# A change to a kernel

A Trainium2 kernel in raw Bass. Each change is traced through the code before it is run; then its result is given, and at the end why.

## The inputs

From the reference program:

~~~python
D_MODEL = 1024
BATCH = 1
SEQ = 256
DEPTH = 2
DEC_BATCH = 8
DEC_SEQ = 1
PAST_LEN = 1024
PAGE_SIZE = 128
N_A_LAYERS = DEPTH // 2
N_B_LAYERS = DEPTH - N_A_LAYERS
RET_HEADS = D_MODEL // 256
RET_DK = D_MODEL // RET_HEADS
RET_DV = 2 * RET_DK
RET_CHUNK = 128
ROPE_BASE = 10000.0
FOX_HEADS = D_MODEL // 64
FOX_HD = 64
Q_BLOCK = 128
N_GROUPS = 4
EXPERTS_PER_GROUP = 8
N_EXPERTS = N_GROUPS * EXPERTS_PER_GROUP
TOP_K_INNER = 2
D_EXPERT = D_MODEL // 4
EPS = 1e-6
NEG_INF = -1e30
kernel_name = 'yoco_retnet_fox_hmoe_step'
~~~

The reference program's inputs, by name, type and shape:

~~~text
x_prompt: float32 [1, 256, 1024]
x_sample: float32 [8, 1, 1024]
c_prompt: float32 [1, 1024]
c_sample: float32 [8, 1024]
state_ret: float32 [1, 8, 4, 256, 512]
cache_k: float32 [80, 128, 16, 64]
cache_v: float32 [80, 128, 16, 64]
cache_logf: float32 [80, 128, 16]
page_table: int32 [8, 8]
w_mod: float32 [2, 1024, 6144]
b_mod: float32 [2, 6144]
g_mix: float32 [2, 1024]
g_ffn: float32 [2, 1024]
w_ret_in: float32 [1, 1024, 6144]
w_ret_out: float32 [1, 2048, 1024]
g_kv: float32 [1024]
w_kvmod: float32 [1024, 2048]
b_kvmod: float32 [2048]
w_kv: float32 [1024, 2048]
w_f: float32 [1024, 16]
b_f: float32 [16]
w_fq: float32 [1, 1024, 1024]
w_fo: float32 [1, 1024, 1024]
w_rg: float32 [2, 1024, 4]
w_re: float32 [2, 1024, 32]
w_e_gate: float32 [2, 1024, 8192]
w_e_up: float32 [2, 1024, 8192]
w_e_down: float32 [2, 8192, 1024]
g_final: float32 [1024]
~~~

## The kernel

This version passes the check below. Parts that the changes do not touch are left out, as marked.

~~~python
from contextlib import ExitStack
import numpy as np
import concourse.bass as bass
from concourse import mybir
F32 = mybir.dt.float32
I32 = mybir.dt.int32
ALU = mybir.AluOpType
ACT = mybir.ActivationFunctionType
AX = mybir.AxisListType.X
ds = bass.ds
P = 128
D = 1024
KT = D // P
TP, NS = 256, 8
T = TP + NS
NC = 1 + NS
RH, RK, RV = 4, 256, 512
RVT = RH * RV // P
FH, HD = 16, 64
# ... lines 20 to 22 left out
NG, EG = 4, 8
NE = NG * EG
FF = D // 4
EPS = 1e-6
# ... lines 27 to 34 stand in the diff
SLOTS = S_MOE1 + 3 * NE
GAMMA = [1.0 - 2.0 ** (-5.0 - h) for h in range(RH)]
CONST = {}
# ... lines 38 to 47 stand in the diff
SH1, SC1, GT1, SH2, SC2, GT2 = range(6)
class Turns:
    def __init__(self):
        self.count = [0] * 8
        self.at = {}
    def add(self, key, bank):
        self.at[key] = (bank, self.count[bank], 0)
        self.count[bank] += 1
    def loop(self, steps, jobs):
        first = list(self.count)
        per = [sum(b == bank for _, b in jobs) for bank in range(8)]
        for key, bank in jobs:
            self.at[key] = (bank, self.count[bank], per[bank])
            self.count[bank] += 1
        self.count = [f + steps * n for f, n in zip(first, per)]
L = [0, 1, 2, 3]
X0, X1, X2, M = 4, 5, 6, 7
def plan_turns():
# ... lines 66 to 102 left out
    for n in range(4):
        for m in range(2):
            t.add(("rout", n, m), L[(2 * n + m) % 4])
    def moe(l):
# ... lines 107 to 120 stand in the diff
    t.add("logfT", X2)
    t.add("F", X0)
# ... lines 123 to 158 left out
class Steps:
    def __init__(self, eng, sem):
        self.eng, self.sem, self.n, self.offset = eng, sem, 0, None
    def step(self, ins):
        ins.then_inc(self.sem, 1)
        self.n += 1
    def wait(self):
        self.eng.wait_ge(self.sem, self.n if self.offset is None else self.offset + self.n)
# ... lines 167 to 172 left out
def build(nc, consts, x_in, c_in, vecs, wsmall, wstream, kcache, vcache, lfcache, ptable, state,
# ... lines 174 to 176 left out
    with ctx:
        def sb(name, shape, dt=F32):
# ... lines 179 to 189 stand in the diff
        cs = sb("cs", [P, KT, NC])
        ring = sb("ring", [P, R, SW])
        mod = [sb(f"mod{l}", [P, 48, NC]) for l in range(2)]
        kvmod = sb("kvmod", [P, 16, NC])
        coef = sb("coef", [P, KT, NC])
        coef2 = sb("coef2", [P, KT, NC])
        root = sb("root", [P, T])
        rstd = sb("rstd", [P, T])
# ... lines 198 to 204 stand in the diff
                self.at = start
            def take(self, *shape, rows=P):
                n = int(np.prod(shape))
                a = arena[0:rows, self.at:self.at + n]
                self.at += n
                assert self.at <= arena_cols, self.at
                if len(shape) == 2:
                    a = a.rearrange("p (a b) -> p a b", a=shape[0])
                if len(shape) == 3:
                    a = a.rearrange("p (a b c) -> p a b c", a=shape[0], b=shape[1])
                return a
# ... lines 216 to 231 left out
        past_pre = gsil.rearrange("p a b -> p (a b)")[:, NS * NPG * FH:2 * NS * NPG * FH] \
            .rearrange("p (b g h) -> p b g h", b=NS, g=NPG)
# ... lines 234 to 251 stand in the diff
        fk = fx.take(KT, T)
        fo = n2
        fv = fx.take(2, D)
# ... lines 255 to 302 left out
        drained = [sem(f"drained{i}") for i in range(8)]
# ... lines 304 to 307 left out
        slot_in = [sem(f"slot_in{r}") for r in range(R)]
        slot_used = sem("slot_used")
# ... lines 310 to 312 left out
        state_read = sem("state_read")
        k_in = [sem(f"k_in{r}") for r in range(4)]
# ... lines 315 to 322 stand in the diff
        h_ready = sem("h_ready")
        x_ready = sem("x_ready")
        o_squared = sem("o_squared")
# ... lines 326 to 335 stand in the diff
        one_ready = sem("one_ready")
        pE_ready = sem("pE_ready")
        lf_stored = sem("lf_stored")
# ... lines 339 to 354 left out
        stored = sem("stored")
        def c_(name, rows=P):
            a, n = CONST[name]
            return cst[0:rows, a:a + n]
        ident, ones = c_("ident"), c_("ones")
# ... lines 360 to 363 left out
        def slot(n, rows=KT):
            return ring[:, n % R, :].rearrange("p (k c) -> p k c", k=rows)
        def turn(key, it=None):
            b, first, per = at[key]
            return b, first if it is None or per == 0 else it * per + first
        def result(eng, key, it=None):
            b, n = turn(key, it)
            eng.wait_ge(filled[b], n + 1)
            return bank[b]
        def free(key):
            return drained[at[key][0]]
        def moved(eng, key, it=None):
            b, n = turn(key, it)
            eng.wait_ge(drained[b], n + 1)
        def bc(ap, shape):
            return ap.to_broadcast(shape)
        block = ctx.enter_context(nc.Block())
        @block.sync
        def _(sp):
            sp.dma_start(cst[:], consts).then_inc(consts_in, 16)
            sp.dma_start(vec[:], vecs).then_inc(consts_in, 16)
            sp.dma_start(wsm[:], wsmall).then_inc(consts_in, 16)
            sp.dma_start(cs[:], c_in).then_inc(consts_in, 16)
# ... lines 387 to 400 stand in the diff
            pool.wait_ge(ids_in, 16)
            with pool.Fori(0, NPAGES) as j:
                page = pool.value_load(page_ids[0:1, ds(j, 1)], min_val=0, max_val=kcache.shape[0] - 1)
                pool.dma_start(past_lf.rearrange("p b g h -> p (b g) h")[:, ds(j, 1), :].rearrange("p a h -> p (a h)"),
                               lfcache[ds(page, 1)].rearrange("a p h -> p (a h)")).then_inc(lf_in, 16)
# ... lines 406 to 409 left out
            for u in range(NS * RH):
                moved(pool, ("vb", u))
                pool.dma_start(ss_out[state_of(u)], st[:, u % 4, :, :]).then_inc(state_out[u % 4], 16)
                nxt = u + 3
                if 4 <= nxt < NS * RH:
                    pool.wait_ge(state_out[nxt % 4], 16 * (nxt // 4))
# ... lines 416 to 420 left out
                    pool.dma_start(st[:, nxt % 4, :, :], state[state_of(nxt)]).then_inc(state_in[nxt % 4], 16)
            def page_of(j):
                return pool.value_load(page_ids[0:1, ds(j, 1)], min_val=0, max_val=kcache.shape[0] - 1)
            def load_page(ring_, cache, sems, r, page):
                pool.dma_start(ring_[:, r, :], cache[ds(page, 1)].rearrange("a p n -> p (a n)")).then_inc(sems[r], 16)
# ... lines 426 to 428 left out
            pool.wait_ge(sp_stored, 16 * RH)
            for j in range(4):
# ... lines 431 to 449 stand in the diff
                load_page(kpg, kcache, k_in, j % 4, page)
            def values_of(b, j, tag=None, it=None):
# ... lines 452 to 459 left out
            with pool.Fori(0, NS - 1) as it:
                b = it + 1
                for j in range(NPG):
# ... lines 463 to 466 left out
                        values_of(it, 4 + j)
                    else:
# ... lines 469 to 475 stand in the diff
        def _(pe):
            first_of_slot = [False]
            def mm(out, w, rhs, start, stop, done=None):
                ins = nc.tensor.matmul(out, w, rhs, start=start, stop=stop, skip_group_check=True)
                if first_of_slot[0]:
                    ins.then_inc(slot_used, 1)
                    first_of_slot[0] = False
                elif done is not None:
                    ins.then_inc(done, 1)
            def turned(out, rows, n, waits, done=None):
# ... lines 486 to 491 left out
            def take_slot(n, it=None, laps=1):
                if it is None:
                    pe.wait_ge(slot_in[n % R], 16 * (n // R + 1))
                else:
                    pe.wait_ge(slot_in[n % R], it * (16 * laps) + 16 * (n // R + 1))
                first_of_slot[0] = n > 0
            def begin(key, it=None):
                b, n = turn(key, it)
                if it is not None or n > 0:
                    pe.wait_ge(drained[b], n)
                return bank[b], filled[b]
# ... lines 503 to 507 left out
            def columns(key, n, m, src, it=None, k0=0, kn=KT):
                w = slot(n)
                ps, full = begin(key, it)
                for k in range(KT):
                    mm(ps[:, 0:T], w[:, k, m * P:(m + 1) * P], src[:, k, :], k == 0, k == KT - 1,
                       full if k == KT - 1 else None)
# ... lines 514 to 668 left out
            for n in range(4):
                outs = []
# ... lines 671 to 688 left out
            def moe(l, base):
                rms(1 + 2 * l)
                pe.wait_ge(h_ready, 2 + 3 * l)
# ... lines 692 to 697 left out
                for c in range(3):
                    n = min(P, T - c * P)
# ... lines 700 to 738 stand in the diff
            ps, full = begin("flogit")
            for k in range(KT):
                mm(ps[0:FH, 0:T], w_f[:, k, :], n2[:, k, :], k == 0, k == KT - 1, full if k == KT - 1 else None)
# ... lines 742 to 755 left out
                    nc.tensor.matmul(ps[0:FH, 0:TP], lf_tok[:, 0, :], c_("upto"), start=True, stop=False,
                                     skip_group_check=True)
                    nc.tensor.matmul(ps[0:FH, P:TP], lf_tok[:, 1, :], c_("upto")[:, 0:P], start=False, stop=True,
                                     skip_group_check=True).then_inc(full, 1)
                values("fv", "fvs", S_KV + 4 + i, n2, i)
            pe.wait_ge(h_ready, 4)
# ... lines 762 to 791 left out
            def window(tag, b, it=None):
# ... lines 793 to 804 left out
                def head_scores(hh):
# ... lines 806 to 809 left out
                    rows = slice(64 * hh, 64 * hh + 64)
                    ps, full = begin(("ps", hh, tag), it)
                    for c in range(2):
                        cols = slice(0, P) if c == 0 else slice(P, 3 * P)
                        keys = slice(0, (c + 1) * P)
# ... lines 815 to 824 left out
                def head_values(hh):
# ... lines 826 to 829 left out
                    rows = slice(64 * hh, 64 * hh + 64)
# ... lines 831 to 878 left out
        def _(act):
            def copy(out, in_, scale=None):
                if scale is None:
                    return nc.scalar.activation(out, in_, ACT.Copy)
                return nc.scalar.activation(out, in_, ACT.Copy, scale=scale)
            act.wait_ge(consts_in, 64)
            nc.scalar.activation(cs[:], cs[:], ACT.Silu).then_inc(cond_ready, 1)
            eps = c_("eps")
# ... lines 887 to 920 left out
            def scale_state(u):
                act.wait_ge(state_in[u % 4], 16 * (u // 4 + 1))
                copy(st[:, u % 4, :, :], st[:, u % 4, :, :], GAMMA[u // NS]).then_inc(state_scaled, 1)
            for i in range(8):
# ... lines 925 to 931 left out
                if i % 2:
                    ps = result(act, ("os", i // 2))
                    copy(osb[0:NS, :], ps[0:NS, :]).then_inc(free(("os", i // 2)), 1)
# ... lines 935 to 945 left out
            def moe(l):
# ... lines 947 to 966 stand in the diff
            nc.scalar.activation(fz[:, 2, :], fz[:, 1, :], ACT.Exp).then_inc(f_exp, 1)
            act.wait_ge(f_exp, 1)
            nc.scalar.activation(fz[:, 3, :], fz[:, 2, :], ACT.Ln, bias=1.0).then_inc(f_exp, 1)
            for i in range(4):
                for m in range(2):
                    ps = result(act, ("fk", i, m))
                    copy(fk[:, 2 * i + m, :], ps[:, 0:T]).then_inc(free(("fk", i, m)), 1)
            act.wait_ge(logf_ready, 1)
            act.dma_start(lf_out, fz[:, 1, :]).then_inc(lf_stored, 16)
            moved(act, ("fk", 3, 0))
            moved(act, ("fk", 3, 1))
            act.dma_start(k_out, fk).then_inc(stored, 16)
            for i in range(4):
                for c in range(2):
                    ps = result(act, ("fv", i, c))
                    copy(fv[:, c, i * 256:(i + 1) * 256], ps[:, 0:256]).then_inc(free(("fv", i, c)), 1)
            moved(act, ("fv", 3, 0))
            moved(act, ("fv", 3, 1))
            act.dma_start(vp_out, fv).then_inc(stored, 16)
# ... lines 986 to 988 left out
            for i in range(4):
                for m in range(2):
                    ps = result(act, ("fq", i, m))
                    copy(fq[:, 2 * i + m, :], ps[:, 0:T], HD ** -0.5).then_inc(free(("fq", i, m)), 1)
# ... lines 993 to 999 left out
            def window(tag, b, it=None):
                if tag != "last":
# ... lines 1002 to 1013 left out
                    for hh in range(2):
                        rows = slice(64 * hh, 64 * hh + 64)
# ... lines 1016 to 1041 left out
        def _(dve):
            own_steps = Steps(dve, dve_steps)
            step, wait = own_steps.step, own_steps.wait
            tt, stt, tsc = nc.vector.tensor_tensor, nc.vector.scalar_tensor_tensor, nc.vector.tensor_scalar
# ... lines 1046 to 1140 left out
            for hd in range(RH):
# ... lines 1142 to 1144 left out
                wait()
                step(tt(oret[:, tiles, :], oret[:, tiles, :], bc(rot[:, hd:hd + 1, :], [P, 4, T]), ALU.mult))
                wait()
                tt(oret[:, tiles, :], oret[:, tiles, :], gsil[:, tiles, :], ALU.mult).then_inc(o_ready, 1)
            def residual(name, gate):
                for n in range(4):
                    for m in range(2):
# ... lines 1152 to 1154 left out
                        tt(ms[:, t, :], ps[:, TP:T], gate[:, t, 1:NC], ALU.mult).then_inc(free((name, n, m)), 1)
                moved(dve, (name, 3, 0))
                moved(dve, (name, 3, 1))
                tt(x[:, :, TP:T], x[:, :, TP:T], ms[:], ALU.add).then_inc(x_ready, 1)
            residual("rout", mod[0][:, 8 * GT1:8 * GT1 + 8, :])
            add_bias("kvmod", kvmod[:], 16, V_BKV)
            def first_max(v, most, is_max, weight, first, best):
                n = v.shape[2]
                step(nc.vector.tensor_reduce(best[0], v, AX, ALU.max))
                wait()
                step(tt(is_max, v, bc(best[0].unsqueeze(2), [P, 3, n]), ALU.is_equal))
                wait()
                step(tt(weight, is_max, bc(first.unsqueeze(1), [P, 3, n]), ALU.mult))
                wait()
                step(nc.vector.tensor_reduce(best[1], weight, AX, ALU.max))
                wait()
                step(tt(most, weight, bc(best[1].unsqueeze(2), [P, 3, n]), ALU.is_equal))
                wait()
# ... lines 1173 to 1181 stand in the diff
                moved(dve, ("logitsT", l))
                grp = lg[:, :, 0:NG]
                le = lg[:, :, NG:36]
                group = r4[:, 3, :, :]
# ... lines 1186 to 1190 left out
                wait()
                sel = r8[:, 0, :, :]
                step(nc.vector.tensor_reduce(sel, le4, AX, ALU.add))
                wait()
                one, two = r8[:, 3, :, :], r8[:, 7, :, :]
                first_max(sel, one, r8[:, 1, :, :], r8[:, 2, :, :], c_("first8"), (r1[:, 2, :], r1[:, 3, :]))
                step(stt(r8[:, 4, :, :], one, NEG, sel, ALU.mult, ALU.add))
                wait()
# ... lines 1199 to 1204 stand in the diff
                step(stt(r1[:, 1, :], r1[:, 7, :], 1.0, r1[:, 0, :], ALU.add, ALU.mult))
                wait()
# ... lines 1207 to 1247 stand in the diff
            normalise(2)
            modulate(n2, coef, G_KV, kvmod, 0, 1)
            modulate(h, coef2, G_MIX1, mod[1], SH1, SC1)
            ps = result(dve, "flogit")
            tsc(fz[:, 0, :], ps[0:FH, 0:T], vec[0:FH, V_BF:V_BF + 1], None, ALU.add).then_inc(free("flogit"), 1)
            moved(dve, "flogit")
            stt(fz[:, 1, :], fz[:, 0, :], -1.0, fz[:, 0, :], ALU.mult, ALU.min).then_inc(f_neg, 1)
            dve.wait_ge(f_exp, 2)
            stt(fz[:, 1, :], fz[:, 0, :], 0.0, fz[:, 3, :], ALU.min, ALU.subtract).then_inc(logf_ready, 1)
            dve.wait_ge(logf_ready, 1)
            tt(lf_diag, bc(ident[0:FH, 0:FH].unsqueeze(1), [FH, NS, FH]),
               bc(fz[:, 1, TP:T].unsqueeze(2), [FH, NS, FH]), ALU.mult).then_inc(diag_ready, 1)
# ... lines 1260 to 1392 left out
            tt(h[:], xn[:], bc(gain[G_FINAL].unsqueeze(2), [P, KT, T]), ALU.mult).then_inc(h_ready, 1)
def constants():
    c = np.zeros((P, N_CONST), np.float32)
    def put(name, value):
        a, n = CONST[name]
        c[:, a:a + n] = value
# ... lines 1399 to 1417 left out
    future = np.where(i[None, :] <= i[:, None], 0.0, NEG)
    put("causal", np.concatenate([future, np.zeros((P, P)), future], 1))
    c[0:FH, CONST["negeye"][0]:CONST["negeye"][0] + FH] = -np.eye(FH)
# ... lines 1421 to 1445 stand in the diff
           w_mod, b_mod, g_mix, g_ffn, w_ret_in, w_ret_out, g_kv, w_kvmod, b_kvmod, w_kv, w_f, b_f,
           w_fq, w_fo, w_rg, w_re, w_e_gate, w_e_up, w_e_down, g_final):
# ... lines 1448 to 1461 left out
    ins = {
        "consts": constants(),
        "x_in": features(np.concatenate([a["x_prompt"][0], a["x_sample"][:, 0]])),
        "c_in": features(np.concatenate([a["c_prompt"], a["c_sample"]])),
        "vecs": vectors,
        "wsmall": np.concatenate(small, 1),
# ... lines 1468 to 1475 left out
    outs = {
# ... lines 1477 to 1484 left out
        args.append(nc.dram_tensor(name, v.shape, mybir.dt.from_np(v.dtype), kind="ExternalInput").ap())
    for name, shape in outs.items():
        args.append(nc.dram_tensor(name, shape, F32, kind="ExternalOutput").ap())
# ... lines 1488 to 1494 left out
    sp = r["sp_out"].transpose(0, 2, 1, 3).reshape(1, 1, RH, RK, RV)
    ss = r["ss_out"].transpose(0, 2, 1, 3).reshape(1, NS, RH, RK, RV)
    return (y[None, :TP], y[TP:, None], sp, ss, k[None, :TP], vp, lf[None, :TP], k[TP:, None], vs, lf[TP:, None])
~~~

## The check

Each version is built for the chip and then run in the instruction-level simulator with its race detector on. The run must end, and the outputs must be finite and agree with the reference within bounds. A version can fail by a data race, a semaphore race, a deadlock, NaN or inf, wrong values, a read of memory that it has not written, or a refusal by the build. The simulator fills memory that was never written with NaN and refuses most reads of bytes that still belong to an earlier tile. The race detector takes semaphore waits and drains, with what follows from them, as order. Queue order serves between TensorE's matmuls and transposes, except in the row-tile case below; on another engine it does not order a compute instruction's write after an earlier compute instruction's read, whatever the distance. It also counts as data races, when nothing orders them, two engines on one PSUM bank and 32-partition quadrant, reads included; two matmuls from different row tiles of one tiling mode into one bank and quadrant; and two Pool instructions in which different Q7 cores both read or both write the same 16 partitions, the cores being counted from each operand's start partition. A wait on an engine's compute instruction covers its earlier compute instructions. Most reads of SBUF or PSUM bytes last written under another tensor's name are refused, padding included.

## Change 1, to the kernel above

~~~diff
--- before.py
+++ after.py
@@ -27,8 +27,16 @@
 NEG = -1e30
 R = 6
 SW = 2048
+PICKS = 2 * T
+WIN = 128
+XW = PICKS // (WIN + 1)
+NW = NE + XW
+PC = -(-PICKS // P)
+PROWS = [min(P, PICKS - c * P) for c in range(PC)]
+TROWS = [min(P, T - c * P) for c in range(3)]
+XS = 3 * XW
 S_MOD0, S_RET, S_RO, S_MOE0 = 0, 24, 72, 88
-S_KV = S_MOE0 + 3 * NE
+S_KV = S_MOE0 + 3 * NE + XS
 S_FQ = S_KV + 8
 S_FO = S_FQ + 4
 S_MOE1 = S_FO + 4
@@ -38,10 +46,14 @@
 _at = 0
 for _name, _n in (("ident", P), ("ones", P), ("half0", P), ("half1", P), ("cosq", T), ("sinq", T),
                   ("cosk", T), ("sink", T), ("decay", RH * TP), ("kdec", 2 * RH), ("upto", TP),
-                  ("causal", 3 * P), ("negeye", FH), ("eps", 1), ("first4", NG), ("first8", EG)):
+                  ("causal", 3 * P), ("negeye", FH), ("eps", 1), ("first4", NG), ("first8", EG),
+                  ("place", PICKS), ("before", 2 * NE), ("back", 4 * NE)):
     CONST[_name] = (_at, _n)
     _at += _n
 N_CONST = _at
+GU_SLOT = [6 * (e // 2) + 2 * (e % 2) for e in range(NE)]
+DN_SLOT = [6 * (e // 2) + 4 + e % 2 for e in range(NE)]
+GU_LAST, DN_LAST = GU_SLOT[-1], DN_SLOT[-1]
 V_BMOD, V_BKV, V_GAIN, V_BF = 0, 96, 112, 160
 N_VEC = 161
 G_MIX0, G_MIX1, G_FFN0, G_FFN1, G_KV, G_FINAL = range(6)
@@ -107,14 +119,20 @@
         t.add(("rms", 1 + 2 * l), X0)
         t.add(("logits", l), X1)
         t.add(("logitsT", l), X1)
-        t.add(("gatesT", l), X2)
-        jobs = []
-        for pr in range(2):
-            for e in range(2):
-                jobs += [(("G", l, pr, e, m), L[m]) for m in range(2)]
-                jobs += [(("U", l, pr, e, m), L[2 + m]) for m in range(2)]
-            jobs += [(("D", l, pr, k), (X0, X1, X2, M)[k % 4]) for k in range(KT)]
-        t.loop(8, jobs)
+        t.add(("count", l), X2)
+        for c in range(3):
+            for i in range(2):
+                t.add(("ht", l, c, i), L[(2 * c + i) % 4])
+        t.add(("place", l), X0)
+        for k in range(KT):
+            for i in range(2):
+                t.add(("sorted", l, k, i), (2 * k + i) % 8)
+        t.loop(NW // 2, [(("GU", l, 0), L[0]), (("GU", l, 1), L[1]), (("aT", l, 0), L[2]), (("aT", l, 1), L[3])] +
+               [(("Y", l, e, i), (X0, X1, X2, M)[2 * e + i]) for e in range(2) for i in range(2)])
+        for c in range(PC):
+            t.add(("gT", l, c), L[c % 4])
+        for k in range(KT):
+            t.add(("sum", l, k), (X0, X1, X2, M)[k % 4])
     moe(0)
     t.add(("rms", 2), X0)
     t.add("flogit", X1)
@@ -179,11 +197,13 @@
             return ctx.enter_context(nc.sbuf_tensor(name, shape, dt))
         def sem(name):
             return ctx.enter_context(nc.semaphore(name))
-        gates_dram = nc.dram_tensor("gates_scratch", (2, NE, T), F32, kind="Internal").ap()
+        y_rows = nc.dram_tensor("y_rows", (PICKS + WIN, D), F32, kind="Internal").ap()
         cst = sb("cst", [P, N_CONST])
         vec = sb("vec", [P, N_VEC])
         wsm = sb("wsm", [P, KT * FH + 2 * KT * 36])
         page_ids = sb("page_ids", [1, NPAGES], I32)
+        start_ids = sb("start_ids", [1, NW + 2], I32)
+        extra_ids = sb("extra_ids", [1, 2 * XW], I32)
         x = sb("x", [P, KT, T])
         xn = sb("xn", [P, KT, T])
         h = sb("h", [P, KT, T])
@@ -198,7 +218,7 @@
         ms = sb("ms", [P, KT, NS])
         past_F = sb("past_F", [P, NS, NPG * FH])
         past_tot = sb("past_tot", [P, NS * FH])
-        arena_cols = 27400
+        arena_cols = 26600
         arena = sb("arena", [P, arena_cols])
         class Region:
             def __init__(self, start):
@@ -234,18 +254,36 @@
         past_sum = gsil.rearrange("p a b -> p (a b)")[:, 2 * NS * NPG * FH:2 * NS * NPG * FH + NS * FH] \
             .rearrange("p (b h) -> p b h", b=NS)
         me = Region(0)
-        act_g = me.take(2, T)
-        glu = me.take(2, T)
-        aff = me.take(4, T)
-        gb = me.take(2, 2, T)
+        act_g = me.take(2, FF)
+        aff = me.take(2, FF)
+        aff_T = me.take(2, 2, P)
+        xw = me.take(2, KT, WIN)
+        x_sorted = me.take(KT, PICKS + WIN)
+        y_sorted = x_sorted.rearrange("p a b -> p (a b)")[:, 0:PC * D].rearrange("p (c n) -> p c n", c=PC)
+        h_tok = me.take(3, D)
+        y_sb = h_tok[:, 0:2, :]
+        pick = me.take(3, PICKS)
+        pick_g = me.take(3, PICKS)
+        pick_two = h_tok.rearrange("p a b -> p (a b)")[:, 0:3 * PICKS].rearrange("p (c n) -> p c n", c=3)
+        pick_gT = me.take(PC, T)
         lg = me.take(3, 36)
         lgT = me.take(T, rows=36)
         r4 = me.take(8, 3, NG)
         r8 = me.take(8, 3, EG)
         r1 = me.take(8, 3)
         le4 = me.take(3, EG, NG)
-        gates = me.take(3, NE)
-        gatesT = me.take(T, rows=NE)
+        chosen = me.take(3, 3, NE)
+        place = me.take(3, NE)
+        where = me.take(2, 3, NE)
+        place_of = me.take(2, 3)
+        count_T = me.take(P, rows=NE)
+        first_n = me.take(2 * NE, rows=1)
+        over = me.take(2 * NE, rows=1)
+        rest = me.take(2 * NE, rows=1)
+        keys = me.take(3, 2 * NE, rows=1)
+        top = me.take(3, 8, rows=1)
+        starts = me.take(NW + 2, rows=1)
+        extra = me.take(2, XW, rows=1)
         fx = Region(0)
         n2 = fx.take(KT, T)
         fq = fx.take(KT, T)
@@ -315,8 +353,14 @@
         v_in = [sem(f"v_in{r}") for r in range(4)]
         k_used = sem("k_used")
         v_used = sem("v_used")
-        gates_out = sem("gates_out")
-        gates_in = [sem(f"gates_in{r}") for r in range(2)]
+        chosen_ready = sem("chosen_ready")
+        pick_ready = sem("pick_ready")
+        pick_g_ready = sem("pick_g_ready")
+        windows_ready = sem("windows_ready")
+        xw_ready = sem("xw_ready")
+        silu_ready = sem("silu_ready")
+        y_stored = [sem(f"y_stored{e}") for e in range(2)]
+        y_in = sem("y_in")
         past_ready = sem("past_ready")
         cond_ready = sem("cond_ready")
         squared = sem("squared")
@@ -326,10 +370,8 @@
         o_rooted = sem("o_rooted")
         o_ready = sem("o_ready")
         dve_steps = sem("dve_steps")
-        aff_ready = sem("aff_ready")
         route_e = sem("route_e")
         route_x = sem("route_x")
-        gates_ready = sem("gates_ready")
         f_exp = sem("f_exp")
         f_neg = sem("f_neg")
         logf_ready = sem("logf_ready")
@@ -387,14 +429,33 @@
             sp.dma_start(x[:], x_in).then_inc(x_loaded, 16)
             for r in range(R):
                 sp.dma_start(ring[:, r, :], wstream[r]).then_inc(slot_in[r], 16)
-            with sp.Fori(1, SLOTS // R) as lap:
-                for r in range(R):
-                    sp.wait_ge(slot_used, lap * R + (r - R + 1))
-                    sp.dma_start(ring[:, r, :], wstream[ds(lap * R + r, 1)].rearrange("a p n -> p (a n)")) \
-                        .then_inc(slot_in[r], 16)
-            for n in range(SLOTS // R * R, SLOTS):
-                sp.wait_ge(slot_used, n - R + 1)
-                sp.dma_start(ring[:, n % R, :], wstream[n]).then_inc(slot_in[n % R], 16)
+            def stream(lo, hi, shift):
+                laps = (hi - lo) // R
+                with sp.Fori(0, laps) as lap:
+                    for n in range(lo, lo + R):
+                        sp.wait_ge(slot_used, lap * R + (n - R + 1))
+                        sp.dma_start(ring[:, n % R, :], wstream[ds(lap * R + (n - shift), 1)]
+                                     .rearrange("a p n -> p (a n)")).then_inc(slot_in[n % R], 16)
+                for n in range(lo + laps * R, hi):
+                    sp.wait_ge(slot_used, n - R + 1)
+                    sp.dma_start(ring[:, n % R, :], wstream[n - shift]).then_inc(slot_in[n % R], 16)
+            def further_windows(l, lo):
+                sp.wait_ge(windows_ready, l + 1)
+                for i in range(XW // 2):
+                    for j in range(6):
+                        n = lo + 6 * i + j
+                        e = 2 * i + (j // 2 if j < 4 else j - 4)
+                        at_e = e if j < 4 else XW + e
+                        first = sp.value_load(extra_ids[0:1, at_e:at_e + 1], min_val=0,
+                                              max_val=GU_LAST if j < 4 else DN_LAST)
+                        sp.wait_ge(slot_used, n - R + 1)
+                        base = (S_MOE0, S_MOE1 - XS)[l] + (j % 2 if j < 4 else 0)
+                        sp.dma_start(ring[:, n % R, :], wstream[ds(first + base, 1)]
+                                     .rearrange("a p n -> p (a n)")).then_inc(slot_in[n % R], 16)
+            stream(R, S_MOE0 + 3 * NE, 0)
+            further_windows(0, S_MOE0 + 3 * NE)
+            stream(S_KV, S_MOE1 + 3 * NE, XS)
+            further_windows(1, S_MOE1 + 3 * NE)
         @block.gpsimd
         def _(pool):
             pool.dma_start(page_ids[:], ptable).then_inc(ids_in, 16)
@@ -431,19 +492,24 @@
                 load_page(kpg, kcache, k_in, j, page_of(j))
             for j in range(4):
                 load_page(vpg, vcache, v_in, j, page_of(j))
-            def load_gates(l):
-                pool.wait_ge(gates_out, 16 * (l + 1))
-                for pr in range(2):
-                    if l == 1:
-                        pool.wait_ge(aff_ready, 4 * 16)
-                    pool.dma_start(gb[:, pr, :, :], gates_dram[l, 2 * pr:2 * pr + 2, :].partition_broadcast(P)) \
-                        .then_inc(gates_in[pr], 16)
-                with pool.Fori(1, 8) as it:
-                    for pr in range(2):
-                        pool.wait_ge(aff_ready, it * 8 + (64 * l - 8 + 4 * (pr + 1)))
-                        src = gates_dram[l, ds(it * 4 + 2 * pr, 2), :].partition_broadcast(P)
-                        pool.dma_start(gb[:, pr, :, :], src).then_inc(gates_in[pr], 16)
-            load_gates(0)
+            def store_windows(l):
+                pool.wait_ge(windows_ready, l + 1)
+                with pool.Fori(0, NW // 2) as it:
+                    first = [pool.value_load(start_ids[0:1, ds(it * 2 + e, 1)], min_val=0, max_val=PICKS)
+                             for e in range(2)]
+                    for e in range(2):
+                        moved(pool, ("Y", l, e, 0), it)
+                        moved(pool, ("Y", l, e, 1), it)
+                        pool.wait_ge(y_stored[1 - e], it * 16 + 16 * (l * (NW // 2) + e))
+                        pool.dma_start(y_rows[ds(first[e], WIN)], y_sb[:, e, :]).then_inc(y_stored[e], 16)
+                for e in range(2):
+                    pool.wait_ge(y_stored[e], 16 * (l + 1) * (NW // 2))
+                pool.wait_ge(xw_ready, (l + 1) * (NW + 2))
+                full = PICKS // P
+                pool.dma_start(y_sorted[:, 0:full, :], y_rows[0:full * P].rearrange("(c p) n -> p c n", p=P)) \
+                    .then_inc(y_in, 16)
+                pool.dma_start(y_sorted[0:PROWS[-1], full, :], y_rows[full * P:PICKS]).then_inc(y_in, 16)
+            store_windows(0)
             for j in range(4, NPG):
                 page = page_of(j)
                 pool.wait_ge(k_used, j - 3)
@@ -469,7 +535,7 @@
                         values_of(b, j - 4, "mid", it)
             for j in range(4, NPG):
                 values_of(NS - 1, j)
-            load_gates(1)
+            store_windows(1)
             for r in range(4):
                 pool.wait_ge(state_out[r], 16 * NS * RH // 4)
         @block.tensor
@@ -700,39 +766,83 @@
                     ins = nc.tensor.transpose(ps[0:n, c * 36:(c + 1) * 36], lgT[:, c * P:c * P + n],
                                               ident[0:36, 0:36])
                 ins.then_inc(full, 1)
-                pe.wait_ge(gates_ready, l + 1)
-                ps, full = begin(("gatesT", l))
+                for c, n in enumerate(TROWS):
+                    for i in range(2):
+                        ps, full = begin(("ht", l, c, i))
+                        for k in range(4):
+                            ins = nc.tensor.transpose(ps[0:n, k * P:(k + 1) * P], h[:, 4 * i + k, c * P:c * P + n],
+                                                      ident)
+                        ins.then_inc(full, 1)
+                pe.wait_ge(chosen_ready, l + 1)
+                ps, full = begin(("count", l))
+                for c, n in enumerate(TROWS):
+                    mm(ps[0:NE, 0:P], chosen[0:n, 2, c, :], ones[0:n, :], c == 0, c == 2, full if c == 2 else None)
+                moved(pe, ("count", l))
+                ps, full = begin(("place", l))
+                before = c_("before", NE)
+                for c, n in enumerate(TROWS):
+                    out = ps[0:n, c * NE:(c + 1) * NE]
+                    for b in range(c):
+                        mm(out, ones[:, 0:n], chosen[:, 2, b, :], b == 0, False)
+                    mm(out, c_("upto", n)[:, 0:n], chosen[0:n, 2, c, :], c == 0, False)
+                    mm(out, count_T[:, 0:n], before[:, 0:NE], False, True)
+                mm(ps[:, 3 * NE:5 * NE], count_T, before, True, True, full)
+                pe.wait_ge(pick_ready, l + 1)
                 for c in range(3):
-                    n = min(P, T - c * P)
-                    ins = nc.tensor.transpose(ps[0:NE, c * P:c * P + n], gates[0:n, c, :], ident[0:n, 0:n])
-                ins.then_inc(full, 1)
-                def pair(pr, it):
-                    n0 = base + 6 * pr
+                    for i in range(2):
+                        moved(pe, ("ht", l, c, i))
+                for k in range(KT):
+                    for i in range(2):
+                        ps, full = begin(("sorted", l, k, i))
+                        for c, n in enumerate(TROWS):
+                            mm(ps[:, 0:T], h_tok[0:n, c, k * P:(k + 1) * P], pick[0:n, c, i * T:(i + 1) * T],
+                               c == 0, c == 2, full if c == 2 else None)
+                def turn_window(e, it):
+                    ps, full = begin(("aT", l, e), it)
+                    moved(pe, ("GU", l, e), it)
+                    for m in range(2):
+                        ins = nc.tensor.transpose(ps[:, m * P:(m + 1) * P], aff[:, e, m * P:(m + 1) * P], ident)
+                    ins.then_inc(full, 1)
+                with pe.Fori(0, NW // 2) as it:
                     for e in range(2):
-                        for what, j in (("G", 0), ("U", 1)):
-                            take_slot(n0 + 2 * e + j, it, 2)
-                            for m in range(2):
-                                columns((what, l, pr, e, m), n0 + 2 * e + j, m, h, it)
-                    down = [slot(n0 + 4 + e, 2) for e in range(2)]
-                    order = [(k, q) for k in range(4) for q in range(2)] + [(k, 2) for k in range(4)] + \
-                            [(k, 3) for k in range(4)] + [(k, q) for k in range(4, KT) for q in range(4)]
-                    take_slot(n0 + 4, it, 2)
-                    outs, seen = {}, -1
-                    for k, q in order:
-                        if q > seen:
-                            pe.wait_ge(aff_ready, it * 8 + (64 * l + 4 * pr + q + 1))
-                            if q == 2:
-                                n1 = n0 + 5
-                                pe.wait_ge(slot_in[n1 % R], it * 32 + 16 * (n1 // R + 1))
-                            seen = q
-                        if k not in outs:
-                            outs[k] = begin(("D", l, pr, k), it)
-                        ps, full = outs[k]
-                        mm(ps[:, 0:T], down[q // 2][:, q % 2, k * P:(k + 1) * P], aff[:, q, :], q == 0, q == 3,
-                           full if q == 3 else slot_used if (k, q) == (KT - 1, 2) else None)
-                with pe.Fori(0, NE // 4) as it:
-                    for pr in range(2):
-                        pair(pr, it)
+                        ps, full = begin(("GU", l, e), it)
+                        pe.wait_ge(xw_ready, it * 2 + (l * (NW + 2) + e + 1))
+                        for j in range(2):
+                            n = base + 2 * e + j
+                            take_slot(n, it)
+                            w = slot(n, 4)
+                            for k in range(4):
+                                mm(ps[:], xw[:, e, 4 * j + k, :], w[:, k, :], j + k == 0, j * k == 3,
+                                   full if j * k == 3 else None)
+                            if e == 1 and j == 0:
+                                turn_window(0, it)
+                    for e in range(2):
+                        n = base + 4 + e
+                        take_slot(n, it)
+                        w = slot(n, 2)
+                        moved(pe, ("aT", l, e), it)
+                        for i in range(2):
+                            ps, full = begin(("Y", l, e, i), it)
+                            for q in range(2):
+                                mm(ps[:], aff_T[:, e, q, :], w[:, q, i * 512:(i + 1) * 512], q == 0, q == 1,
+                                   full if q else None)
+                            if e == 0 and i == 0:
+                                turn_window(1, it)
+                pe.wait_ge(pick_g_ready, l + 1)
+                for s, rows in enumerate(PROWS):
+                    ps, full = begin(("gT", l, s))
+                    for c, n in enumerate(TROWS):
+                        ins = nc.tensor.transpose(ps[0:rows, c * P:c * P + n], pick_g[0:n, c, s * P:s * P + rows],
+                                                  ident[0:n, 0:n])
+                    ins.then_inc(full, 1)
+                for s in range(PC):
+                    moved(pe, ("gT", l, s))
+                pe.wait_ge(y_in, 32 * (l + 1))
+                for k in range(KT):
+                    ps, full = begin(("sum", l, k))
+                    for s, rows in enumerate(PROWS):
+                        mm(ps[:, 0:T], y_sorted[0:rows, s, k * P:(k + 1) * P], pick_gT[0:rows, s, :], s == 0,
+                           s == PC - 1, full if s == PC - 1 else None)
             moe(0, S_MOE0)
             rms(2)
             pe.wait_ge(h_ready, 3)
@@ -947,20 +1057,39 @@
                 rms(1 + 2 * l)
                 ps = result(act, ("logits", l))
                 copy(lgT, ps[0:36, 0:T]).then_inc(free(("logits", l)), 1)
+                for c, n in enumerate(TROWS):
+                    for i in range(2):
+                        ps = result(act, ("ht", l, c, i))
+                        copy(h_tok[0:n, c, i * 512:(i + 1) * 512], ps[0:n, :]).then_inc(free(("ht", l, c, i)), 1)
+                ps = result(act, ("count", l))
+                copy(count_T, ps[0:NE, 0:P]).then_inc(free(("count", l)), 1)
                 act.wait_ge(route_x, l + 1)
                 nc.scalar.activation(r4[:, 4, :, :], r4[:, 0, :, :], ACT.Exp)
                 nc.scalar.activation(r1[:, 7, :], r1[:, 6, :], ACT.Exp).then_inc(route_e, 1)
-                moved(act, ("gatesT", l))
-                act.dma_start(gates_dram[l], gatesT).then_inc(gates_out, 16)
-                with act.Fori(0, NE // 4) as it:
-                    for pr in range(2):
-                        for e in range(2):
-                            for m in range(2):
-                                ps = result(act, ("G", l, pr, e, m), it)
-                                b, n = turn(("U", l, pr, e, m), it)
-                                act.wait_ge(drained[b], n)
-                                nc.scalar.activation(act_g[:, m, :], ps[:, 0:T], ACT.Silu) \
-                                    .then_inc(free(("G", l, pr, e, m)), 1)
+                for k in range(KT):
+                    for i in range(2):
+                        ps = result(act, ("sorted", l, k, i))
+                        copy(x_sorted[:, k, i * T:(i + 1) * T], ps[:, 0:T]).then_inc(free(("sorted", l, k, i)), 1)
+                def half_out(e, it):
+                    ps = result(act, ("Y", l, e, 0), it)
+                    act.wait_ge(y_stored[e], it * 16 + 16 * l * (NW // 2))
+                    copy(y_sb[:, e, 0:512], ps[:]).then_inc(free(("Y", l, e, 0)), 1)
+                def window_turned(e, it):
+                    ps = result(act, ("aT", l, e), it)
+                    copy(aff_T[:, e, :, :], ps[:, 0:2 * P].rearrange("p (m n) -> p m n", m=2)) \
+                        .then_inc(free(("aT", l, e)), 1)
+                with act.Fori(0, NW // 2) as it:
+                    for e in range(2):
+                        ps = result(act, ("GU", l, e), it)
+                        nc.scalar.activation(act_g[:, e, :], ps[:, 0:FF], ACT.Silu).then_inc(silu_ready, 1)
+                        if e == 0:
+                            window_turned(0, it)
+                    half_out(0, it)
+                    window_turned(1, it)
+                    half_out(1, it)
+                for s, rows in enumerate(PROWS):
+                    ps = result(act, ("gT", l, s))
+                    copy(pick_gT[0:rows, s, :], ps[0:rows, 0:T]).then_inc(free(("gT", l, s)), 1)
             moe(0)
             rms(2)
             act.wait_ge(f_neg, 1)
@@ -1173,9 +1302,9 @@
             def moe(l):
                 normalise(1 + 2 * l)
                 step(nc.vector.memset(lg, 0.0))
+                step(nc.vector.memset(place, 0.0))
+                step(nc.vector.memset(x_sorted[:, :, PICKS:], 0.0))
                 modulate(h, coef, G_FFN0 + l, mod[l], SH2, SC2)
-                dve.wait_ge(h_ready, 2 + 3 * l)
-                step(nc.vector.memset(xn[:], 0.0))
                 ps = result(dve, ("logitsT", l))
                 nc.vector.tensor_copy(lg[:, 0:2, :], ps[:, 0:72].rearrange("p (c n) -> p c n", c=2))
                 nc.vector.tensor_copy(lg[0:NS, 2, :], ps[0:NS, 72:108]).then_inc(free(("logitsT", l)), 1)
@@ -1199,6 +1328,53 @@
                 first_max(r8[:, 4, :, :], two, r8[:, 5, :, :], r8[:, 6, :, :], c_("first8"),
                           (r1[:, 4, :], r1[:, 5, :]))
                 tt(r1[:, 6, :], r1[:, 4, :], r1[:, 2, :], ALU.subtract).then_inc(route_x, 1)
+                for i, choice in enumerate((one, two)):
+                    for c in range(3):
+                        step(tt(chosen[:, i, c, :].rearrange("p (g e) -> p g e", g=NG),
+                                bc(group[:, c, :].unsqueeze(2), [P, NG, EG]),
+                                bc(choice[:, c:c + 1, :], [P, NG, EG]), ALU.mult))
+                wait()
+                tt(chosen[:, 2, :, :], chosen[:, 0, :, :], chosen[:, 1, :, :], ALU.add).then_inc(chosen_ready, 1)
+                ps = result(dve, ("place", l))
+                step(nc.vector.tensor_copy(place[:, 0:2, :], ps[:, 0:2 * NE].rearrange("p (c n) -> p c n", c=2)))
+                step(nc.vector.tensor_copy(place[0:NS, 2, :], ps[0:NS, 2 * NE:3 * NE]))
+                nc.vector.tensor_copy(first_n, ps[0:1, 3 * NE:5 * NE]).then_inc(free(("place", l)), 1)
+                moved(dve, ("place", l))
+                for i in range(2):
+                    step(tt(where[:, i, :, :], chosen[:, i, :, :], place, ALU.mult))
+                wait()
+                step(nc.vector.tensor_reduce(place_of, where, AX, ALU.add))
+                wait()
+                for c, n in enumerate(TROWS):
+                    step(tsc(pick[0:n, c, :], c_("place", n), place_of[0:n, 0, c:c + 1], None, ALU.is_equal))
+                wait()
+                for c, n in enumerate(TROWS):
+                    ins = stt(pick[0:n, c, :], c_("place", n), place_of[0:n, 1, c:c + 1], pick[0:n, c, :],
+                              ALU.is_equal, ALU.add)
+                ins.then_inc(pick_ready, 1)
+                first, number = first_n[:, 0:NE], first_n[:, NE:2 * NE]
+                step(tsc(over[:, 0:NE], number, WIN + 0.5, None, ALU.is_gt))
+                step(tsc(over[:, NE:2 * NE], number, 2 * WIN + 0.5, None, ALU.is_gt))
+                step(tt(rest[:, 0:NE], first, number, ALU.add))
+                step(tsc(rest[:, NE:2 * NE], first, 2.0 * WIN, None, ALU.add))
+                step(nc.vector.tensor_copy(starts[:, 0:NE], first))
+                step(nc.vector.memset(starts[:, NE:NW + 2], float(PICKS)))
+                wait()
+                step(tsc(rest, rest, -1.0, float(PICKS + WIN), ALU.mult, ALU.add))
+                for i in range(2):
+                    step(tt(keys[:, 1 + i, :], over, c_("back", 1)[:, i * 2 * NE:(i + 1) * 2 * NE], ALU.mult))
+                wait()
+                step(tt(keys[:, 0, :], over, rest, ALU.mult))
+                wait()
+                for i in range(3):
+                    step(nc.vector.max(top[:, i, :], keys[:, i, :]))
+                wait()
+                step(tsc(starts[:, NE:NW], top[:, 0, 0:XW], -1.0, float(PICKS), ALU.mult, ALU.add))
+                step(tsc(extra[:, 0, :], top[:, 1, 0:XW], -1.0, float(GU_LAST), ALU.mult, ALU.add))
+                step(tsc(extra[:, 1, :], top[:, 2, 0:XW], -1.0, float(DN_LAST), ALU.mult, ALU.add))
+                wait()
+                step(nc.vector.tensor_copy(extra_ids[:], extra.rearrange("p a b -> p (a b)")))
+                nc.vector.tensor_copy(start_ids[:], starts).then_inc(windows_ready, 1)
                 dve.wait_ge(route_e, l + 1)
                 step(nc.vector.tensor_reduce(r1[:, 0, :], r4[:, 4, :, :], AX, ALU.add))
                 wait()
@@ -1207,41 +1383,47 @@
                 step(nc.vector.reciprocal(r1[:, 2, :], r1[:, 1, :]))
                 wait()
                 step(tt(r1[:, 3, :], r1[:, 2, :], r1[:, 7, :], ALU.mult))
-                step(tt(r8[:, 1, :, :], one, bc(r1[:, 2, :].unsqueeze(2), [P, 3, EG]), ALU.mult))
-                wait()
-                step(tt(r8[:, 2, :, :], two, bc(r1[:, 3, :].unsqueeze(2), [P, 3, EG]), ALU.mult))
-                wait()
-                step(tt(r8[:, 4, :, :], r8[:, 1, :, :], r8[:, 2, :, :], ALU.add))
-                wait()
-                for c in range(3):
-                    ins = tt(gates[:, c, :].rearrange("p (g e) -> p g e", g=NG),
-                             bc(group[:, c, :].unsqueeze(2), [P, NG, EG]),
-                             bc(r8[:, 4, c:c + 1, :], [P, NG, EG]), ALU.mult)
-                ins.then_inc(gates_ready, 1)
-                ps = result(dve, ("gatesT", l))
-                nc.vector.tensor_copy(gatesT, ps[0:NE, 0:T]).then_inc(free(("gatesT", l)), 1)
-                with dve.Fori(0, NE // 4) as it:
-                    for pr in range(2):
-                        for e in range(2):
-                            for m in range(2):
-                                moved(dve, ("G", l, pr, e, m), it)
-                                ps = result(dve, ("U", l, pr, e, m), it)
-                                tt(glu[:, m, :], ps[:, 0:T], act_g[:, m, :], ALU.mult) \
-                                    .then_inc(free(("U", l, pr, e, m)), 1)
-                                moved(dve, ("U", l, pr, e, m), it)
-                                if e == 0 and m == 0:
-                                    dve.wait_ge(gates_in[pr], it * 16 + (128 * l + 16))
-                                tt(aff[:, 2 * e + m, :], glu[:, m, :], gb[:, pr, e, :], ALU.mult) \
-                                    .then_inc(aff_ready, 1)
-                        for k in range(KT):
-                            ps = result(dve, ("D", l, pr, k), it)
-                            tt(xn[:, k, :], ps[:, 0:T], xn[:, k, :], ALU.add).then_inc(free(("D", l, pr, k)), 1)
-                for k in range(4, KT):
-                    moved(dve, ("D", l, 1, k), NE // 4 - 1)
+                wait()
+                for i in range(2):
+                    result(dve, ("sorted", l, KT - 1, i))
+                for c, n in enumerate(TROWS):
+                    for i in range(2):
+                        out = pick_g if i == 0 else pick_two
+                        step(tsc(out[0:n, c, :], c_("place", n), place_of[0:n, i, c:c + 1],
+                                 r1[0:n, 2 + i, c:c + 1], ALU.is_equal, ALU.mult))
+                wait()
+                for c, n in enumerate(TROWS):
+                    ins = tt(pick_g[0:n, c, :], pick_g[0:n, c, :], pick_two[0:n, c, :], ALU.add)
+                ins.then_inc(pick_g_ready, 1)
+                def take_window(e, start):
+                    nc.vector.tensor_copy(xw[:, e, :, :], x_sorted[:, :, ds(start, WIN)]).then_inc(xw_ready, 1)
+                def start_of(w):
+                    return dve.value_load(start_ids[0:1, w], min_val=0, max_val=PICKS)
+                dve.wait_ge(windows_ready, l + 1)
+                starts_01 = [start_of(slice(e, e + 1)) for e in range(2)]
+                for k in range(KT - 4, KT):
+                    for i in range(2):
+                        moved(dve, ("sorted", l, k, i))
+                for e in range(2):
+                    take_window(e, starts_01[e])
+                with dve.Fori(0, NW // 2) as it:
+                    nxt = [start_of(ds(it * 2 + (2 + e), 1)) for e in range(2)]
+                    for e in range(2):
+                        ps = result(dve, ("GU", l, e), it)
+                        dve.wait_ge(silu_ready, it * 2 + (l * NW + e + 1))
+                        tt(aff[:, e, :], ps[:, FF:2 * FF], act_g[:, e, :], ALU.mult) \
+                            .then_inc(free(("GU", l, e)), 1)
+                        take_window(e, nxt[e])
+                    for e in range(2):
+                        ps = result(dve, ("Y", l, e, 1), it)
+                        dve.wait_ge(y_stored[e], it * 16 + 16 * l * (NW // 2))
+                        nc.vector.tensor_copy(y_sb[:, e, 512:D], ps[:]).then_inc(free(("Y", l, e, 1)), 1)
                 gate = mod[l][:, 8 * GT2:8 * GT2 + 8, :]
-                step(tt(ms[:], xn[:, :, TP:T], gate[:, :, 1:NC], ALU.mult))
-                for t in range(KT):
-                    stt(x[:, t, 0:TP], xn[:, t, 0:TP], gate[:, t, 0:1], x[:, t, 0:TP], ALU.mult, ALU.add)
+                for k in range(KT):
+                    ps = result(dve, ("sum", l, k))
+                    step(tt(ms[:, k, :], ps[:, TP:T], gate[:, k, 1:NC], ALU.mult))
+                    stt(x[:, k, 0:TP], ps[:, 0:TP], gate[:, k, 0:1], x[:, k, 0:TP], ALU.mult, ALU.add) \
+                        .then_inc(free(("sum", l, k)), 1)
                 wait()
                 tt(x[:, :, TP:T], x[:, :, TP:T], ms[:], ALU.add).then_inc(x_ready, 1)
             moe(0)
@@ -1421,25 +1603,31 @@
     put("eps", EPS)
     put("first4", NG - np.arange(NG))
     put("first8", EG - np.arange(EG))
+    put("place", 1 + np.arange(PICKS))
+    e = np.arange(NE)
+    a = CONST["before"][0]
+    c[0:NE, a:a + 2 * NE] = np.concatenate([e[:, None] < e[None, :], np.eye(NE)], 1)
+    gu, dn = GU_LAST - np.array(GU_SLOT), DN_LAST - np.array(DN_SLOT)
+    put("back", np.concatenate([gu, gu, dn, dn]))
     return c
 def features(a):
     return np.ascontiguousarray(a.reshape(a.shape[0], -1, P).transpose(2, 1, 0))
 def column_slots(w):
     return w.reshape(KT, P, -1, 256).transpose(2, 1, 0, 3).reshape(-1, P, SW)
 def weight_stream(w_mod, w_kvmod, w_ret_in, w_ret_out, w_kv, w_fq, w_fo, w_gate, w_up, w_down):
-    s = np.empty((SLOTS, P, SW), np.float32)
+    s = np.empty((SLOTS - XS, P, SW), np.float32)
     s[S_MOD0:S_MOD0 + 24] = column_slots(w_mod[0])
     s[S_RET:S_RET + 48:2] = column_slots(w_ret_in)
     s[S_RET + 1:S_RET + 48:2] = column_slots(w_mod[1])
     s[S_RO:S_RO + 16:2] = w_ret_out.reshape(2, KT, P, 4, 256).transpose(3, 0, 2, 1, 4).reshape(8, P, SW)
     s[S_RO + 1:S_RO + 16:2] = column_slots(w_kvmod)
-    s[S_KV:S_KV + 8] = column_slots(w_kv)
-    s[S_FQ:S_FQ + 4] = column_slots(w_fq)
-    s[S_FO:S_FO + 4] = column_slots(w_fo)
-    for l, base in ((0, S_MOE0), (1, S_MOE1)):
+    s[S_KV - XS:S_KV - XS + 8] = column_slots(w_kv)
+    s[S_FQ - XS:S_FQ - XS + 4] = column_slots(w_fq)
+    s[S_FO - XS:S_FO - XS + 4] = column_slots(w_fo)
+    for l, base in ((0, S_MOE0), (1, S_MOE1 - XS)):
         m = s[base:base + 3 * NE].reshape(NE // 2, 6, P, SW)
-        for j, w in ((0, w_gate), (1, w_up)):
-            m[:, j:4:2] = column_slots(w[l]).reshape(NE // 2, 2, P, SW)
+        gu = np.stack([w_gate[l].reshape(2, 4, P, NE // 2, 2, FF), w_up[l].reshape(2, 4, P, NE // 2, 2, FF)], 5)
+        m[:, 0:4] = gu.transpose(3, 4, 0, 2, 1, 5, 6).reshape(NE // 2, 4, P, SW)
         m[:, 4:6] = w_down[l].reshape(NE // 2, 2, 2, P, D).transpose(0, 1, 3, 2, 4).reshape(NE // 2, 2, P, SW)
     return s
 def kernel(x_prompt, x_sample, c_prompt, c_sample, state_ret, cache_k, cache_v, cache_logf, page_table,
~~~

### Trace

**1. The diff by hunk.**
- Constants: PICKS=528, WIN=128, XW=528//129=4, NW=36, PC=5, PROWS=[128,128,128,128,16], TROWS=[128,128,8], XS=12. S_KV=196, S_FQ=204, S_FO=208, S_MOE1=212.
- CONST gains "place", "before", "back" (720 columns), plus the slot tables.
- Turns: count X2; ht on L; place X0; sorted on all eight banks; an 18-trip loop of GU, aT, Y; gT; sum.
- Memory: y_rows in DRAM, start_ids, extra_ids, arena 27400→26600, and a new `me` region.
- Semaphores: nine added, gates_out, gates_in, aff_ready and gates_ready removed.
- SP: stream and further_windows. Pool: store_windows. PE, ACT and DVE: the new MoE.
- Host: constants and weight stream.

**2. Space.** In bytes, cst grows 2880, start_ids 152 (160 padded), extra_ids 32, and the arena shrinks 3200. The net is −128, so what fitted still fits. `me` ends as follows: x_sorted 3584–8832, h_tok –11904, pick –13488, pick_g –15072, pick_gT –16392, last take 18336, under 26600. Most of the other regions' takes are left out.

**3. Weight stream.** stream(6,184,0) has 29 laps covering 6..179, then 180..183. further_windows(0) gives 184..195. stream(196,308,12) has 18 laps to 303, then 304..307, the last from row 295. The host array has 308−12=296 rows. further_windows(1) gives 308..319. PE takes 18·6=108 slots from 88 (to 195) and from 212 (to 319). `take_slot(n, it)` waits it·16+16·(n//6+1), matching six slots a trip. The largest dynamic row is 200+95=295.

**4. Is a slot reloaded while in use?** SP waits slot_used ≥ n−5, the first matmul of slot n−5. PE finishes each slot before the next slot's first `mm`; the turn_window calls use transpose directly and come after `first_of_slot` is cleared. The Trainium skill (TensorE) says matmuls complete in program order. This closes.

**5. Weight layout.** `gu` transposes to (pair, e, j, p, k, gate/up, f), so slot row k is 512 wide and feature (4j+k)·128+p meets `xw[:, e, 4 * j + k, :]`. Gate is columns 0:256 and up is 256:512, as ACT and DVE read. Down is (pair, e, p, q, D), which matches aff_T[q].

**6. Place counts.** For c=1 the b=0 matmul has start=True, clearing the bank's bits. Does that lose c=0? The skill's PSUM page says bits clear, not data, and c=0 is complete. The last `mm(..., True, True, full)` is safe alike. The place is an inclusive rank plus lower experts' counts, so 1..528, against `1 + np.arange(PICKS)`. Partitions 8.. of chunk 2 hold zero from the memset. Row tiles start at partition 0 throughout.

**7. Extra windows.** For number>128 the start is 528−(656−first−number)=first+number−128. For number>256 there is also first+128. Five extras would need more than 528 picks (257+257+129=643), so four suffice. Starts and experts both ascend, so the separate `max` calls agree. Expert 31 has a "back" key of 0, which decodes to GU_LAST and DN_LAST, itself. Unused windows start at 528, into zeroed pad, and store to rows 528..655. starts[36:38] stay 528 for the prefetch.

**8. Store order.** Overrun rows must be overwritten by later experts. Pool waits `y_stored[1 - e], it * 16 + 16 * (l * (NW // 2) + e)`. For it=0, e=1 that is y_stored[0]≥16; for it=1, e=0 it is y_stored[1]≥16; at it=17, e=1 it is y_stored[0]≥288. Every store follows the previous completion. Each semaphore has one DMA in flight, so no early fill occurs. Rows 0..527 are all written.

**9. Loop handshakes.** xw_ready: two before the loop, two per trip, 38 per layer. PE at it=0 needs 1 and 2, at it=1 needs 3 and 4, at it=17 needs 35 and 36. Pool needs 38 before overwriting x_sorted through y_sorted. DVE rewrites xw[e] after `result(dve, ("GU", l, e), it)`, when PE has read it. act_g is rewritten after GU of the next trip, which PE begins only after DVE's drained increment. aff is rewritten after the next GU, behind the transposes. ACT and DVE both read the GU bank, ordered by silu_ready = 2·it+36·l+e+1.

**10. Cycle of waits?** PE: GU0, half GU1, aT0 (needs silu0 and DVE), rest of GU1, Y00, aT1 (needs silu1), Y01, Y10, Y11. ACT: silu0, aT0, silu1, Y00, aT1, Y10. DVE: GU0, GU1, Y01, Y11. Y00 is filled before aT1 is asked for, so ACT's order fits. ACT's and DVE's waits on y_stored name the previous trip only. SP's wait on windows_ready comes after slots 6..183, and windows_ready needs none later. No cycle.

**11. Aliases on h_tok.** pick_two is written after both `result(dve, ("sorted", l, KT - 1, i))`, behind every PE read of h_tok. ACT's first y_sb write waits on Y00, which follows xw_ready, which follows the pick_g add that read pick_two. y_sb is rewritten only after y_stored[e].

**12. Removed waits.** DVE's h_ready wait guarded the xn memset; both go, and xn is no longer accumulated. x now comes from PSUM: `step(tt(ms...))` and then the stt that frees the bank, whose completion covers the former. The final tt touches only TP:T after wait().

**13. Router scratch.** chosen follows first_max's final wait(). place is memset many waits before its copies, and `moved(dve, ("place", l))` covers those. start_ids' copy carries windows_ready and covers extra_ids; Pool, SP and DVE all wait on it. The two pointer scalars in the pick_g tsc are both fp32.

**14. The larger `me` against DMAs.** Layer 1's pad memset hits fk (4224–6336 if fx is consecutive). Is k_out ordered before it? The old gatesT spanned 4044–4308, overlapping fk, so the passing kernel had to order that read before a DVE write. For fv, fz, kpg, vpg and st, the takes and their waits are left out. Pages 0..3 load beside layer 0's MoE. `sp_stored` is waited first, so they appear to share the retention state's place; two 4096-column rings at the arena's top would start at 18408, above 18336. That is an inference, and it stays the open risk.

**15. Sum.** y_in reaches 32 per layer before PE reads; slice 4 uses 16 rows in y_sorted and pick_gT alike. gT's bank 0 second turn waits for ACT's drain.

**16. Weighing.** No printed line gives a fault. The riskiest visible access is the y_sorted load over x_sorted, closed by `pool.wait_ge(xw_ready, (l + 1) * (NW + 2))`. The residual doubt is a race through arena placements not printed. The forecast is a pass.

Verdict before the run: it passes the check (chance of passing: 73 in 100).

### Result

The version failed with a data race.

~~~text
RaceCondition: Single-core race (core 0)
WRITE(arena) without proper synchronization with prior op READ(arena) that updates stored to 16, but this WRITE only waited on stored >= 0. The prior op is SDMA packets on HWDGE queue of Activation (qActDynamicHW) engines 0,1,2,3,4,5,6,7,8,9,10,11,12,13,14,15 (#5 on engine 0).
Prior Instruction I-4887 : ACT DMACopy wait:S[drained3]>=43 out=[dt.float32@k_out_set:[[2112, 128], [1, 2112]]] in=[dt.float32@arena_set+4224:[[26600, 128], [1, 2112]]] queue=qActDynamicHW mode=Copy oob_is_err=True cce_op=AluOpType.bypass single_packet=False ant_dge_precooked=True  update:S[stored]+=16
Current Instruction I-6279 : DVE Memset out=[dt.float32@arena_set+4112:[[26600, 128], [656, 8], [1, 128]]] mode=Const constant=0  update:S[dve_steps]++1
  F
~~~

## Trying a fix

The message sets the DVE memset of `x_sorted[:, :, PICKS:]` against the k_out DMA, whose completion brings `stored` to 16; DVE has waited only for 0. The pad starts at 3584 + 528 = 4112 with stride 656, while `fk` fills 4224 to 6336, so the second pad row, 4768 to 4896, lies in it. The new `me` region and this memset set it off in layer 1. `drained` counts order ACT's copies into `fk`, never the DMA's read. Step 14 inferred that order from the old kernel. The same slip holds for `vp_out`: `fv` likely follows `fk` and lies under `x_sorted`; `fz`, read by `lf_out`, may lie under the region too. A repair needs completion waits ahead of layer 1; ACT, just after issuing `vp_out`, covers itself, PE and DVE.

~~~diff
--- before.py
+++ after.py
@@ -1113,4 +1113,6 @@
             moved(act, ("fv", 3, 1))
             act.dma_start(vp_out, fv).then_inc(stored, 16)
+            act.wait_ge(stored, 32)
+            act.wait_ge(lf_stored, 16)
             moved(act, ("fvs", 2))
             moved(act, ("fvs", 3))
~~~

The first DMA brings `stored` to 16 and `vp_out` to 32, so the wait counts both, and later ACT increments follow it. DVE reaches layer 1 only through ACT's later results, which carry the order. No waited DMA depends on later ACT work. The open risks are a left-out store of the sample values whose source lies under the larger region, and a left-out earlier increment of `stored`; either could bring a second failure. Chance of passing: 62 in 100.

The patched version passed the check.

The passing run bears out that the waits close the reported race; the patched version was not run on a chip. The patch cures it. It gives up the overlap of the stores with ACT's next work, the `fq` copies among it; waits on DVE ahead of the layer 1 memsets could keep that, if their counts took in every increment that `stored` can have had by then; left-out lines may hold such increments. The place of `fz` is a guess at left-out lines, and the `lf_stored` wait was not tested alone.

## Why change 1 failed

The deciding rule is in the Trainium skill's DMA page: a DMA's data is known to have been moved only once the full completion increment has arrived. A chip has no order here either. A late read would put zeros into `k_out`; whether it would be that late was not run. Before the change no printed DVE write stood on `fk` at the head of `moe`; what ordered the later `gatesT` write is not printed.

The trace in hindsight. Step 14 went wrong. It found the pair, "Layer 1's pad memset hits fk", then closed it with "the passing kernel had to order that read before a DVE write". That does not carry over. The old `gatesT` (4044 to 4308) was the only old `me` buffer reaching `fk`, and DVE wrote it on 32 partitions only. The new memset writes all 128, right after `normalise(1 + 2 * l)`.

The step also did not list the blocks. The first, at 4112, already reaches 4224 to 4239 of `fk`, and those at 6736, 7392 and 8048 lie in `fv` (6336 to 8384). It counted the take of `fv` among those left out, although `fv = fx.take(2, D)` and `act.dma_start(vp_out, fv)` are both printed.

Step 16 then named the `y_sorted` load as the riskiest visible access, although step 14 held an unclosed overlap. Its "No printed line gives a fault" was false: the memset and the `k_out` DMA are both printed, and no printed wait on `stored` stands between them. Recounting the offsets, slots and laps of steps 2, 3 and 14 gives the same numbers.

To carry over. When a region that aliases the source of an outgoing DMA is laid out anew, intersect each later write with that source and find the wait that proves the DMA complete, most surely one on its own completion semaphore, on the writing engine or on one that it has since waited for, before the write. Order that an old write had need not cover a new one on more partitions or earlier in the same function.
